# A change to a kernel

A Trainium2 kernel in raw Bass. Each change is traced through the code before it is run; then its result is given, and at the end why.

## The inputs

From the reference program:

~~~python
D_MODEL = 2048
BATCH = 1
SEQ = 256
DEPTH = 1
DEC_BATCH = 8
DEC_SEQ = 1
PAST_LEN = 2048
PAGE_SIZE = 128
HEAD_DIM = 128
H_DN = 8
H_MOBA = 8
W_DN = H_DN * HEAD_DIM
W_MOBA = H_MOBA * HEAD_DIM
W_MIX = W_DN + W_MOBA
CONV_W = 4
CONV_CH = 3 * W_DN
DN_CHUNK = 64
MOBA_BLOCK = 256
MOBA_TOPK = 3
MOBA_Q_CHUNK = 16
N_BUCKETS = 32
MAX_DISTANCE = 128
N_MEM = 256
H_X = 4
W_X = H_X * HEAD_DIM
D_FF = -(-(8 * D_MODEL) // (3 * 256)) * 256
ALPHA = (2 * DEPTH) ** 0.25
BETA_INIT = (8 * DEPTH) ** -0.25
LN_EPS = 1e-5
RMS_EPS = 1e-6
L2_EPS = 1e-6
OFF_ZA = 3 * W_DN
OFF_BA = 4 * W_DN
OFF_AA = OFF_BA + H_DN
OFF_QB = OFF_AA + H_DN
OFF_KB = OFF_QB + W_MOBA
OFF_VB = OFF_KB + W_MOBA
W_IN_COLS = OFF_VB + W_MOBA
kernel_name = 'hybrid_gdn_moba_decoder_step'
~~~

The reference program's inputs, by name, type and shape:

~~~text
x_prompt: float32 [1, 256, 2048]
x_sample: float32 [8, 1, 2048]
cache_k: float32 [1, 160, 128, 8, 128]
cache_v: float32 [1, 160, 128, 8, 128]
cache_mem_k: float32 [1, 8, 256, 4, 128]
cache_mem_v: float32 [1, 8, 256, 4, 128]
state_dn: float32 [1, 8, 8, 128, 128]
state_conv: float32 [1, 8, 3, 3072]
page_table: int32 [8, 16]
mem_prompt: float32 [1, 256, 2048]
w_in: float32 [1, 2048, 7184]
dn_conv_w: float32 [1, 4, 3072]
dn_a_log: float32 [1, 8]
dn_dt_bias: float32 [1, 8]
dn_norm_w: float32 [1, 128]
w_out: float32 [1, 2048, 2048]
rel_bias: float32 [32, 8]
x_wq: float32 [1, 2048, 512]
x_wkv: float32 [1, 2048, 1024]
x_wo: float32 [1, 512, 2048]
ffn_w1: float32 [1, 2048, 11264]
ffn_w2: float32 [1, 5632, 2048]
ln_g: float32 [1, 3, 2048]
ln_b: float32 [1, 3, 2048]
~~~

## The kernel

This version passes the check below. Parts that the changes do not touch are left out, as marked.

~~~python
from contextlib import ExitStack
import math
import numpy as np
import concourse.bass as bass
from concourse import mybir
F32 = mybir.dt.float32
F32R = mybir.dt.float32r
I32 = mybir.dt.int32
U32 = mybir.dt.uint32
ACT = mybir.ActivationFunctionType
ALU = mybir.AluOpType
AXX = mybir.AxisListType.X
ds = bass.ds
P = 128
D_MODEL = 2048
KC = D_MODEL // P
SEQ = 256
NSAMP = 8
T = SEQ + NSAMP
H = 8
HX = 4
N_MEM = 256
PAST = 2048
PAGE = 128
PAGES = PAST // PAGE
BLOCKS = PAST // 256
TOPK = 3
D_FF = 5632
CONV_W = 4
W_IN_COLS = 7184
ALPHA = 2.0 ** 0.25
SCALE = P ** -0.5
LN_EPS, RMS_EPS, L2_EPS = 1e-5, 1e-6, 1e-6
NEG = -1e30
LEVELS = 7
CONV_ROWS = NSAMP * (CONV_W - 1) * 24
OHW = 384
_C = {}
# ... lines 39 to 44 left out
C_COLS = _at
def shape_constants():
    c = np.zeros((P, C_COLS), np.float32)
    def part(name):
        a, w = _C[name]
        return c[:, a:a + w]
# ... lines 51 to 60 left out
    def bucket(d):
        d = np.maximum(d, 0)
        ratio = np.log(np.maximum(d, 16).astype(np.float32) / np.float32(16)) / np.float32(math.log(8))
        large = np.minimum(16 + (ratio.astype(np.float32) * np.float32(16)).astype(np.int32), 31)
        return np.where(d < 16, d, large)
# ... lines 66 to 75 left out
class Steps:
    def __init__(self, sem, names, start=0):
        self.sem, self.start = sem, start
        self.n = len(names)
        self.order = {name: j + 1 for j, name in enumerate(names)}
        assert len(self.order) == self.n, names
    def at(self, name, i=0):
        return i * self.n + (self.start + self.order[name])
    def begin(self, i):
        return i * self.n + self.start
def wait(eng, steps, name, i=0):
    eng.wait_ge(steps.sem, steps.at(name, i))
def build(nc, a, o):
    ctx = ExitStack()
    with ctx:
        def sb(name, shape, dt=F32, stack=ctx):
            return stack.enter_context(nc.sbuf_tensor(name, shape, dt))
        def sem(name):
            return ctx.enter_context(nc.semaphore(name))
        def steps(name, names, start=0):
            return Steps(sem(name), names, start)
        x_scratch = nc.dram_tensor("x_scratch", (2, P, KC, T), F32).ap()
        gr_scratch = nc.dram_tensor("gr_scratch", (H, OHW), F32).ap()
        pid_scratch = nc.dram_tensor("pid_scratch", (64, 8), I32).ap()
        C = sb("C", [P, C_COLS])
        def const(name, rows=P):
            at, w = _C[name]
            return C[0:rows, at:at + w]
# ... lines 104 to 106 left out
        raw = sb("raw", [P, 2, KC, P])
        wh = sb("wh", [P, 2, KC, P], F32R)
        wl = sb("wl", [P, 2, KC, P], F32R)
# ... lines 110 to 130 left out
        brow = sb("brow", [64, 130], stack=mix)
        scores = sb("scores", [P, PAGES, 64], stack=mix)
        pt = sb("pt", [P, 2 * TOPK, 64], stack=mix)
        pown = sb("pown", [P, NSAMP, H], stack=mix)
# ... lines 135 to 138 left out
        s0 = ExitStack()
        mem_h = sb("mem_h", [P, KC, N_MEM], F32R, s0)
        mem_l = sb("mem_l", [P, KC, N_MEM], F32R, s0)
        abh = sb("abh", [P, KC, 16], F32R, s0)
        abl = sb("abl", [P, KC, 16], F32R, s0)
        s0.close()
        pj_flat = pj[:].rearrange("p a n -> p (a n)")
        stage = pj_flat[:, 0:8192].rearrange("p (s n) -> p s n", s=4)
        kv_flat = kv[:].rearrange("p a n -> p (a n)")
        rows = kv_flat[:, 0:1024].rearrange("p (s n) -> p s n", s=8)
        at = 1024
        def small(width, rows_=P):
            nonlocal at
            at += width
            return kv_flat[0:rows_, at - width:at]
        abw = small(KC * 16).rearrange("p (k n) -> p k n", k=KC)
        abt = small(T, 16)
        ab = small(48).rearrange("p (c n) -> p c n", c=3)
        a_log, dt_bias = small(8), small(8)
        y1 = small(24).rearrange("p (c n) -> p c n", c=3)
        y2 = small(24).rearrange("p (c n) -> p c n", c=3)
        y3 = small(24).rearrange("p (c n) -> p c n", c=3)
        gsp = small(64, 8).rearrange("p (b n) -> p b n", b=8)
        bsp = small(64, 8).rearrange("p (b n) -> p b n", b=8)
        relb = small(8, 33)
        relr = small(64, 32).rearrange("p (b n) -> p b n", b=8)
        gr = small(OHW, 8)
        sc = small(CONV_ROWS)
        sc_v = sc.rearrange("p (b j c) -> p j c b", b=NSAMP, j=3)
        ctmp = small(24 * NSAMP).rearrange("p (c b) -> p c b", c=24)
        assert at <= 16 * T
        sA = ExitStack()
        kring = sb("kring", [P, 5, H, P], stack=sA)
        qrow = sb("qrow", [P, H, P], stack=sA)
        qdiag = sb("qdiag", [P, H, P], stack=sA)
        srow = sb("srow", [P, PAGES, H], stack=sA)
        ct = sb("ct", [P, 3, T], stack=sA)
        cs = sb("cs", [P, 2, T], stack=sA)
        rs = sb("rs", [P, 2, T], stack=sA)
        cwi = sb("cwi", [P, CONV_W, 3], stack=sA)
        sA.close()
        sS = ExitStack()
        sraw = sb("sraw", [64, PAST], stack=sS)
        gate = sb("gate", [64, BLOCKS], stack=sS)
        best = sb("best", [64, 8], stack=sS)
        best_i = sb("best_i", [64, 8], U32, sS)
        best_f = sb("best_f", [64, 8], stack=sS)
        ptab_i = sb("ptab_i", [64, PAGES], I32, sS)
        ptab = sb("ptab", [64, PAGES], stack=sS)
        pick_page = sb("pick_page", [64, TOPK, 2, BLOCKS], stack=sS)
        page_f = sb("page_f", [64, 8], stack=sS)
# ... lines 190 to 192 left out
        def four(name, n=4):
            return sb(name, [P, n, P], stack=sB)
# ... lines 195 to 199 left out
        sE = ExitStack()
        logits = sb("logits", [64, PAGES, P], stack=sE)
        probs = sb("probs", [64, TOPK * 256 + 1], stack=sE)
        pstat = sb("pstat", [64, 3], stack=sE)
# ... lines 204 to 224 left out
        V_SLOT = 2 * TOPK * P
# ... lines 226 to 239 left out
        at = 0
        def room(width, rows_=P):
            nonlocal at
            at += width
            return spare[0:rows_, at - width:at]
# ... lines 245 to 263 left out
        psum_g = ctx.enter_context(nc.psum_tensor("psum_g", [P, 2, 512], F32))
        M = ctx.enter_context(nc.psum_tensor("M", [P, 6, 512], F32))
# ... lines 266 to 268 left out
        hi_done, raw_used, mm_done, psum_free = (sem(n) for n in ("hi_done", "raw_used", "mm_done", "psum_free"))
# ... lines 270 to 282 left out
        mk_pe = steps("mk_pe", ["a0", "a1", "a2", "a3"])
        r_pool, r_pe, r_act, r_dve = (steps(f"r_{e}", [name]) for e, name in (
            ("pool", "diag"), ("pe", "qrow"), ("act", "qrow"), ("dve", "scores")))
        a_pe = steps("a_pe", ["norm"])
        a_act = steps("a_act", ["silu_qk", "silu_v", "square", "log", "rsq"], start=1)
# ... lines 288 to 305 left out
        e_out = sem("e_out")
        c_pe = steps("c_pe", ["sk", "tv", "sc", "ub", "pv", "tp", "so", "oo"], start=1)
        c_act = steps("c_act", ["ks", "qs", "vs", "tv", "e0", "e1", "tp"])
        c_dve = steps("c_dve", ["kv", "vm", "u", "dg", "sd", "mx", "uk", "st", "rc", "pn", "pw", "pv", "so", "oo"], start=1)
        slope_in, state_in, state_out, rows_out = ([sem(f"{n}{p}") for p in range(2)] for n in (
            "slope_in", "state_in", "state_out", "rows_out"))
        v_full = [sem(f"v_full{h}") for h in range(H)]
        v_used = sem("v_used")
        turn_stored = sem("turn_stored")
        f_pe = steps("f_pe", ["rms"])
        f_act = steps("f_act", ["sq", "log", "rsq", "hi0", "hi1"])
        f_dve = steps("f_dve", ["ow", "oz", "lo0", "lo1"])
        k_full = [sem(f"k_full{s}") for s in range(5)]
        k_used, k_mult, k4_used = sem("k_used"), sem("k_mult"), sem("k4_used")
        d_resid, x_back = sem("d_resid"), sem("x_back")
        acc_done = sem("acc_done")
        q4 = range(4)
        l_pe = steps("l_pe", ["sum", "var"])
        l_act = steps("l_act", ["mean"] + [f"s{g}" for g in q4] + ["log", "rstd"] + [f"{n}{g}" for g in q4 for n in "ah"])
        l_dve = steps("l_dve", [f"c{g}" for g in q4] + [f"n{g}" for g in q4] + [f"lo{g}" for g in q4])
        xk_full, xv_full = sem("xk_full"), sem("xv_full")
        x_pool = steps("x_pool", [f"qd{b}" for b in range(NSAMP)])
        x_pe = steps("x_pe", ["sc"] + [f"b{b}" for b in q4] + ["pt"] + [f"b{b}" for b in range(4, 8)] +
                     ["rows", "out", "dt", "do"])
        x_act = steps("x_act", ["exp", "pt", "dexp", "dpt", "oh", "osh"])
        x_dve = steps("x_dve", ["mx"] + [f"t{b}" for b in range(3)] + ["rc", "pn"] + [f"t{b}" for b in range(3, 8)] +
# ... lines 332 to 337 left out
        STAGES = {}
        at_unit = 0
        for name, n in (("wkv", 8), ("q", 8), ("a", 32), ("b", 16), ("out", 16), ("xq", 4), ("xo", 4),
                        ("w1a", 32), ("w2a", 16), ("w1b", 32), ("w2b", 16), ("w1c", 24), ("w2c", 16)):
            STAGES[name] = (at_unit // 4, n // 4)
            at_unit += n
        block = ctx.enter_context(nc.Block())
        def load_unit(sp, turn, u, src, nk=KC):
            sp.wait_ge(raw_used, turn * 4 + (u + 1))
            sp.dma_start(raw[:, u % 2, 0:nk], src).then_inc(raw_full[u % 2], 16)
        def upper(act, turn, u, nk=KC):
            act.wait_ge(raw_full[u % 2], turn * 32 + 16 * (u // 2 + 1))
            act.wait_ge(mm_done, turn * 4 + (u + 1))
            nc.scalar.copy(wh[:, u % 2, 0:nk], raw[:, u % 2, 0:nk]).then_inc(hi_done, 1)
        def lower(dve, turn, u, nk=KC):
            dve.wait_ge(hi_done, turn * 4 + (u + 1))
            nc.vector.tensor_tensor(wl[:, u % 2, 0:nk], raw[:, u % 2, 0:nk], wh[:, u % 2, 0:nk].bitcast(F32),
                                    ALU.subtract).then_inc(raw_used, 1)
        def upper_next(act, turn, u, nk=KC):
            upper(act, turn, u + 1, nk) if u < 3 else upper(act, turn + 1, 0, nk)
        def lower_next(dve, turn, u, nk=KC):
            lower(dve, turn, u + 1, nk) if u < 3 else lower(dve, turn + 1, 0, nk)
        def products(pe, out, s, w_at, x_hi, x_lo, nk):
            for k in range(nk):
                hi_w, lo_w = w_at(wh, s, k), w_at(wl, s, k)
                nc.tensor.matmul(out, hi_w, x_hi(k), start=(k == 0), stop=False)
                nc.tensor.matmul(out, hi_w, x_lo(k), start=False, stop=False)
                last = nc.tensor.matmul(out, lo_w, x_hi(k), start=False, stop=(k == nk - 1))
            return last
        def unit(pe, turn, u, x_hi, x_lo, width=T, nk=KC):
            pe.wait_ge(raw_used, turn * 4 + (u + 3))
            pe.wait_ge(psum_free, turn * 4 + (u + 1))
            products(pe, psum_g[:, u % 2, 0:width], u % 2, lambda w, s, k: w[:, s, k],
                     x_hi, x_lo, nk).then_inc(mm_done, 1)
        def unit_done(eng, turn, u):
            eng.wait_ge(mm_done, turn * 4 + (u + 3))
        def unit_slots(pe, turn, u, between):
            pe.wait_ge(raw_used, turn * 4 + (u + 3))
            pe.wait_ge(psum_free, turn * 4 + (u + 1))
            out = psum_g[:, u % 2, 0:T]
            for k in range(KC):
                nc.tensor.matmul(out, wh[:, u % 2, k], xh[:, k], start=(k == 0), stop=False)
                nc.tensor.matmul(out, wh[:, u % 2, k], xl[:, k], start=False, stop=False)
                last = nc.tensor.matmul(out, wl[:, u % 2, k], xh[:, k], start=False, stop=(k == KC - 1))
                if k == KC - 1:
                    last.then_inc(mm_done, 1)
                if k % 2:
                    between(8 * u + k // 2)
        def w_view(w):
            return w.rearrange("(k p) n -> p k n", p=P)
        w_in = w_view(a["w_in"][0])
        XH, XL = (lambda k: xh[:, k]), (lambda k: xl[:, k])
        def settle(eng):
            eng.wait_ge(d_const, 16)
        E_OUT = 16 * 7
        GROUPS = [("w1a", "w2a", 0, 16), ("w1b", "w2b", 16, 16), ("w1c", "w2c", 32, 12)]
        FF = D_FF // P
        END = STAGES["w2c"][0] + STAGES["w2c"][1]
        def mix_room_free(eng):
            wait(eng, f_dve, "lo1")
            eng.wait_ge(turn_stored, 8 + 2)
        SP_HEADS = 5
        def load_values(eng, kind, i, par, heads):
            for h in heads:
                _, pages = nc.values_load_multi_w_load_instructions(
                    pid_scratch[ds(i * 16 + (par * 8 + h), 1), 0:6], engines={kind}, min_val=0,
                    max_val=a["cache_v"].shape[1] - 1)
                eng.wait_ge(v_used, i * 16 + (par * 8 + h + 1))
                for t in range(6):
                    eng.dma_start(v_pages[h][:, t], a["cache_v"][0, ds(pages[t], 1), :, h].rearrange("a t d -> t (a d)"))\
                       .then_inc(v_full[h], 16)
        @block.sync
        def _(sp):
            sp.dma_start(C[:], a["constants"]).then_inc(d_const, 16)
# ... lines 412 to 416 left out
            wkv = w_view(a["x_wkv"][0])
            sp.wait_ge(raw_used, 1)
            for t in range(2):
                sp.dma_start(stage[:, 2 + t], xp[:, t]).then_inc(d_x, 16)
# ... lines 421 to 467 left out
            for u in range(4):
                sp.wait_ge(raw_used, turn * 4 + (u + 1))
                sp.dma_start(raw[:, u % 2].rearrange("p (k c) n -> p k (c n)", c=4), x_wo[:, :, u * 512:(u + 1) * 512])\
                  .then_inc(raw_full[u % 2], 16)
            w1, w2 = w_view(a["ffn_w1"][0]), w_view(a["ffn_w2"][0])
            for s1_, s2_, first, nk in GROUPS:
                turn, n = STAGES[s1_]
                with sp.Fori(0, n) as i:
# ... lines 476 to 478 left out
                with sp.Fori(0, n) as i:
                    for u in range(4):
                        load_unit(sp, i + turn, u, w2[:, first:first + nk, ds((i * 4 + u) * P, P)], nk)
            y = o["y_prompt"][0].rearrange("(t p) d -> p t d", p=P)
            for r in range(4):
# ... lines 484 to 490 left out
            sp.wait_ge(s_out, 64)
        @block.gpsimd
        def _(pool):
            pool.sem_inc(turn_stored, 2)
            nc.gpsimd.memset(ab, 0.0).then_inc(s_pool.sem, 1)
            wait(pool, s_pool, "ab0")
            nc.gpsimd.memset(relb[32:33], NEG).then_inc(s_pool.sem, 1)
            pool.wait_ge(d_small, 64)
            wait(pool, s_pool, "neg")
            nc.gpsimd.tensor_copy(relr, relb[0:32].unsqueeze(1).to_broadcast([32, 8, 8])).then_inc(s_pool.sem, 1)
            wait(pool, s_dve, "lo15")
            wait(pool, s_dve, "xs")
            pool.dma_start(x_scratch[0], xh[:].bitcast(F32)).then_inc(d_xs, 16)
            pool.dma_start(x_scratch[1], xl[:].bitcast(F32)).then_inc(d_xs, 16)
            turn, n = STAGES["a"]
            k_pages = a["cache_k"][0]
            pages = a["page_table"]
            pool.wait_ge(psum_free, 4 * turn + 2)
            def spread(i):
                nc.gpsimd.tensor_tensor(qdiag[:], ident.unsqueeze(1).to_broadcast([P, H, P]),
                                        qb[:, :, ds(i + SEQ, 1)].to_broadcast([P, H, P]),
                                        ALU.mult).then_inc(r_pool.sem, 1)
            def load_page(page, slot, free, at):
                pool.wait_ge(free, at)
                pool.dma_start(kring[:, slot].rearrange("p h d -> p (h d)"),
                               k_pages[ds(page, 1)].rearrange("a t h d -> t (a h d)")).then_inc(k_full[slot], 16)
            def multiply(i, g):
                pool.wait_ge(k_full[3 + g % 2], i * 32 + 16 * (g // 2 + 1))
                page = kring[:, 3 + g % 2]
                nc.gpsimd.tensor_tensor(page, page, qrow[:], ALU.mult).then_inc(k_mult, 1)
            def load_pages(i):
                for g in range(4):
                    _, page = nc.values_load_multi_w_load_instructions(
                        pages[ds(i, 1), 4 * g:4 * g + 4], engines={mybir.EngineType.Pool}, min_val=0,
                        max_val=k_pages.shape[0] - 1)
                    for p in range(3):
                        load_page(page[p], p, k_used, i * 12 + (3 * g + p + 1))
                    load_page(page[3], 3 + g % 2, k4_used, i * 4 + (g + 1))
                    if g == 1:
                        wait(pool, r_act, "qrow", i)
                    if g:
                        multiply(i, g - 1)
                multiply(i, 3)
            def head_tables(i):
                wait(pool, r_pool, "diag", i)
                settle(pool)
                nc.gpsimd.tensor_copy(cwi[:], conv_w[:].rearrange("p j (s h) -> p j s h", s=3)[:, :, :, ds(i, 1)]
                                      .rearrange("p j s a -> p j (s a)")).then_inc(a_pool.sem, 1)
                pool.wait_ge(psum_free, i * 4 + (4 * turn + 5))
                settle(pool)
                nc.gpsimd.tensor_copy(edge[:].rearrange("p (s h) n -> p s h n", s=3)[:, :, ds(i, 1), :]
                                      .rearrange("p s a n -> p s (a n)"),
                                      pj[:, 0:24].rearrange("p (s h) n -> p s h n", s=3)[:, :, ds(i, 1), SEQ - 3:T]
                                      .rearrange("p s a n -> p s (a n)")).then_inc(a_pool.sem, 1)
            spread(0)
            load_pages(0)
            with pool.Fori(0, n - 1) as i:
                wait(pool, r_pe, "qrow", i)
                spread(i + 1)
                head_tables(i)
# ... lines 551 to 555 left out
            turn, n = STAGES["b"]
            def over(row, n=4):
                return row.unsqueeze(1).to_broadcast([P, n, P])
            wait(pool, se_act, "ghc")
            wait(pool, a_dve, "k", 7)
            pool.wait_ge(d_pid, 16)
            with pool.Fori(0, n) as i:
                nc.gpsimd.tensor_tensor(tg[:], over(const("tri")), g_hc[:, ds(i * 2, 2)].rearrange("p h c -> p (h c)")
                                        .unsqueeze(2).to_broadcast([P, 4, P]), ALU.mult).then_inc(b_pool.sem, 1)
                wait(pool, b_pool, "tg", i)
                settle(pool)
                nc.gpsimd.tensor_copy(k2[:].rearrange("p (h c) n -> p h (c n)", c=2),
                                      pj[:, ds(i * 2 + 8, 2), 0:SEQ]).then_inc(b_pool.sem, 1)
                wait(pool, b_pool, "k2", i)
                nc.gpsimd.tensor_tensor(xi[:], over(ident), over(ones), ALU.mult).then_inc(b_pool.sem, 1)
                wait(pool, b_pool, "x", i)
                nc.gpsimd.tensor_tensor(yi[:], over(ident), over(ones), ALU.mult).then_inc(b_pool.sem, 1)
                wait(pool, b_dve, "at0", i)
                for l in lv:
# ... lines 575 to 577 left out
                    mask = C[:, _C["levels"][0] + l * P:_C["levels"][0] + (l + 1) * P]
                    nc.gpsimd.tensor_tensor(cm[l % 2][:], at0[:], over(mask), ALU.mult).then_inc(b_pool.sem, 1)
                wait(pool, b_pool, f"cm{LEVELS - 1}", i)
                wait(pool, b_dve, "sf", i)
# ... lines 582 to 613 left out
        def _(act):
# ... lines 615 to 665 left out
            def by_head(col):
                return M[:, 2, col:col + 16].rearrange("p (h c) -> p h c", c=2)
# ... lines 668 to 679 left out
            act.dma_start(gr_scratch, gr).then_inc(gr_done, 16)
            turn, n = STAGES["q"]
            with act.Fori(0, n) as i:
                for u in range(4):
                    upper_next(act, i + turn, u)
                    unit_done(act, i + turn, u)
                    settle(act)
                    nc.scalar.copy(qb[:, ds(i * 4 + u, 1)].rearrange("p a n -> p (a n)"),
                                   psum_g[:, u % 2, 0:T]).then_inc(psum_free, 1)
            turn, n = STAGES["a"]
            def queries(i):
                wait(act, r_pe, "qrow", i)
                act.wait_ge(k_used, i * 12 + 3)
                act.wait_ge(k4_used, i * 4 + 2)
                nc.scalar.copy(qrow[:].rearrange("p (a h) n -> p a (h n)", a=2), M[:, 0:2]).then_inc(r_act.sem, 1)
            def project(i, u):
                upper_next(act, i + turn, u)
                unit_done(act, i + turn, u)
                settle(act)
                nc.scalar.activation(pj[:, ds(i + 8 * u, 1)].rearrange("p a n -> p (a n)"), psum_g[:, u % 2, 0:T],
                                     ACT.Copy if u < 3 else ACT.Silu).then_inc(psum_free, 1)
            def sum_page(i, g):
                act.wait_ge(k_mult, i * 4 + (g + 1))
                for h in range(H):
                    row = kring[:, 3 + g % 2, h]
                    last = nc.scalar.activation(row, row, ACT.Copy, accum_out=srow[:, 4 * g + 3, h:h + 1])
                last.then_inc(k4_used, 1)
            def convolved(i):
                wait(act, a_dve, "t32", i)
                wait(act, a_dve, "smp", i)
                wait(act, a_pool, "edge", i)
                nc.scalar.activation(cs[:], ct[:, 0:2], ACT.Silu).then_inc(a_act.sem, 1)
                nc.scalar.activation(pj[:, ds(i + 16, 1)].rearrange("p a n -> p (a n)"), ct[:, 2],
                                     ACT.Silu).then_inc(a_act.sem, 1)
                wait(act, a_act, "silu_qk", i)
                nc.scalar.activation(rs[:], cs[:], ACT.Square).then_inc(a_act.sem, 1)
            def norms(i):
                wait(act, a_pe, "norm", i)
                nc.scalar.activation(rs[:], M[:, 2:4, 0:T], ACT.Ln, bias=L2_EPS).then_inc(a_act.sem, 1)
                wait(act, a_act, "log", i)
                nc.scalar.activation(rs[:], rs[:], ACT.Exp, scale=-0.5).then_inc(a_act.sem, 1)
            queries(0)
            for u in range(4):
                project(0, u)
                sum_page(0, u)
            with act.Fori(0, n - 1) as i:
                wait(act, r_dve, "scores", i)
                queries(i + 1)
                project(i + 1, 0)
                convolved(i)
                project(i + 1, 1)
                sum_page(i + 1, 0)
                norms(i)
                project(i + 1, 2)
                sum_page(i + 1, 1)
                project(i + 1, 3)
                sum_page(i + 1, 2)
                sum_page(i + 1, 3)
            convolved(n - 1)
            norms(n - 1)
            for r in range(NSAMP):
                act.dma_start(ptab_i[r * H:(r + 1) * H], a["page_table"][r:r + 1].to_broadcast([H, PAGES])).then_inc(d_ptab, 16)
            wait(act, se_pe, "rows")
            nc.scalar.copy(sraw[:].rearrange("p (g n) -> p g n", g=4), M[0:64, 0:4]).then_inc(se_act.sem, 1)
            nc.scalar.copy(g_hc[:], gates[:, 0:2].rearrange("p c h -> p h c")).then_inc(se_act.sem, 1)
            act.wait_ge(d_ptab, 16 * NSAMP)
            nc.scalar.copy(ptab[:], ptab_i[:]).then_inc(se_act.sem, 1)
            turn, n = STAGES["b"]
            wait(act, a_dve, "k", 7)
            with act.Fori(0, n) as i:
# ... lines 750 to 753 left out
                def evacuate(u):
                    unit_done(act, i + turn, u)
                    settle(act)
                    nc.scalar.copy(kv[:, ds(i * 4 + u, 1)].rearrange("p a n -> p (a n)"),
                                   psum_g[:, u % 2, 0:T]).then_inc(psum_free, 1)
# ... lines 759 to 816 left out
            wait(act, e_dve, "max")
            nc.scalar.activation(probs[:], probs[:], ACT.Exp, bias=pstat[:, 0:1], accum_out=pstat[:, 1:2]).then_inc(e_act.sem, 1)
            wait(act, e_pe, "pt")
            nc.scalar.copy(pt[:].rearrange("p j n -> p (j n)"), M[:, 0, 0:384]).then_inc(e_act.sem, 1)
            wait(act, e_dve, "pown")
            act.wait_ge(e_out, E_OUT)
            with act.Fori(0, 4) as i:
                for par in range(2):
                    j = 2 * i + par
                    def head(x):
                        return x[:, ds(j, 1), 0:SEQ].rearrange("p a n -> p (a n)")
# ... lines 828 to 836 left out
                    nc.scalar.activation(att_p[:, 0, 0:P], M[:, 0, 0:P], ACT.Exp, bias=astat[:, 0, 0:1],
                                         accum_out=astat[:, 1, 0:1]).then_inc(c_act.sem, 1)
                    nc.scalar.activation(att_p[:, 1], M[:, 0, 256:512], ACT.Exp, bias=astat[:, 0, 1:2],
                                         accum_out=astat[:, 1, 1:2]).then_inc(c_act.sem, 1)
                    wait(act, c_pe, "tp", j)
                    nc.scalar.copy(att_pt[:].rearrange("p w n -> p (w n)"), M[:, 1, 0:384]).then_inc(c_act.sem, 1)
# ... lines 843 to 886 left out
            for h in range(HX):
                for t in range(2):
                    w = 2 * h + t
                    ins = nc.scalar.activation(xatt_p[:, w * 256:(w + 1) * 256], M[:, h, t * 256:(t + 1) * 256], ACT.Exp,
                                               bias=xp_stat[:, 0, w:w + 1], accum_out=xp_stat[:, 1, w:w + 1])
            ins.then_inc(x_act.sem, 1)
            wait(act, x_pe, "pt")
            nc.scalar.copy(xatt_pt.rearrange("p (h n) -> p h n", h=HX), M[:, 0:4]).then_inc(x_act.sem, 1)
            wait(act, x_dve, "dmx")
            nc.scalar.activation(xprob, psum_g[0:32, 0, 0:N_MEM], ACT.Exp, bias=xs_stat[:, 0:1],
                                 accum_out=xs_stat[:, 1:2]).then_inc(x_act.sem, 1)
            wait(act, x_pe, "dt")
            nc.scalar.copy(xpt.rearrange("p t n -> p (t n)"), psum_g[:, 1, 0:64]).then_inc(x_act.sem, 1)
# ... lines 900 to 906 left out
            layer_norm(1)
            for s1_, s2_, first, nk in GROUPS:
                turn, n = STAGES[s1_]
                with act.Fori(0, n) as i:
# ... lines 911 to 918 left out
                with act.Fori(0, n - last) as i:
                    for u in range(4):
                        upper_next(act, i + turn, u, nk if last else KC)
                if last:
                    for u in range(3):
                        upper_next(act, turn + n - 1, u, nk)
            layer_norm(2)
            for r in range(4):
                wait(act, y_pe, f"g{2 * r}")
                nc.scalar.copy(y_rows[:, 0, r * 512:(r + 1) * 512], M[:, 2 + 2 * (r % 2)]).then_inc(y_act.sem, 1)
            for half in range(2):
                wait(act, y_pe, f"s{half}")
                nc.scalar.copy(ys_rows[:, half * 1024:(half + 1) * 1024].rearrange("p (b n) -> p b n", b=2),
                               (psum_g[0:8, :] if half == 0 else M[0:8, 0:2])).then_inc(y_act.sem, 1)
        @block.vector
        def _(dve):
            dve.sem_inc(raw_used, 2)
            for done in (b_dve, c_dve):
                dve.sem_inc(done.sem, 1)
            dve.sem_inc(gl_done, 2)
            dve.sem_inc(k_used, 3)
            dve.sem_inc(k4_used, 2)
            for g in range(16):
                wait(dve, s_act, f"hi{g}")
                hi, lo = (mem_h, mem_l) if g < 8 else (xh, xl)
                part = (slice(None), slice(2 * (g % 8), 2 * (g % 8) + 2), slice(0, 256))
                nc.vector.tensor_tensor(lo[part], M[:, g % 4].rearrange("p (c n) -> p c n", c=2),
                                        hi[part].bitcast(F32), ALU.subtract).then_inc(s_dve.sem, 1)
                if g == 7:
                    lower(dve, 0, 0)
            wait(dve, s_act, "sc2")
            nc.vector.tensor_tensor(xl[:, :, SEQ:T], M[:, 4, 0:P].rearrange("p (b c) -> p c b", b=NSAMP),
                                    xh[:, :, SEQ:T].bitcast(F32), ALU.subtract).then_inc(s_dve.sem, 1)
            wait(dve, s_act, "abh")
            nc.vector.tensor_tensor(abl[:], abw, abh[:].bitcast(F32), ALU.subtract).then_inc(s_dve.sem, 1)
            turn, n = STAGES["wkv"]
            with dve.Fori(0, n) as i:
                for u in range(4):
                    lower_next(dve, i, u)
            wait(dve, s_pe, "abt")
            wait(dve, s_pool, "ab0")
# ... lines 960 to 962 left out
            dve.wait_ge(d_small, 64)
            def by_chunk(row):
                return row.unsqueeze(1).to_broadcast([P, 3, H])
            nc.vector.tensor_tensor(y1, ab[:, :, 8:16], by_chunk(dt_bias), ALU.add).then_inc(s_dve.sem, 1)
            wait(dve, s_dve, "y")
# ... lines 968 to 985 left out
                if j:
                    wait(dve, s_dve, "cv0" if j == 1 else "cv1a")
                nc.vector.tensor_tensor(ctmp if j else sconv[:], sc_v[:, j], w, ALU.mult).then_inc(s_dve.sem, 1)
                if j:
                    wait(dve, s_dve, f"cv{j}")
                    nc.vector.tensor_tensor(sconv[:], sconv[:], ctmp, ALU.add).then_inc(s_dve.sem, 1)
            turn, n = STAGES["q"]
            with dve.Fori(0, n) as i:
                for u in range(4):
                    lower_next(dve, i + turn, u)
            turn, n = STAGES["a"]
            head = lambda s, i: pj[:, ds(i + 8 * s, 1)].rearrange("p a n -> p (a n)")
            def score(i, g):
                for p in range(4 * g, 4 * g + 3):
                    dve.wait_ge(k_full[p % 4], i * 64 + 16 * (g + 1))
                    for h in range(H):
                        last = nc.vector.tensor_tensor_reduce(
                            out=kring[:, p % 4, h], in0=kring[:, p % 4, h], in1=qrow[:, h], scale=1.0,
                            scalar=0.0, op0=ALU.mult, op1=ALU.add, accum_out=srow[:, p, h:h + 1])
                    last.then_inc(k_used, 1)
            def keep_scores(i):
                dve.wait_ge(k_used, i * 12 + (12 + 3))
                dve.wait_ge(k4_used, i * 4 + (4 + 2))
                nc.vector.tensor_copy(scores[:, :, ds(i * H, H)], srow[:]).then_inc(r_dve.sem, 1)
            def convolve(i):
                wait(dve, a_pool, "cwi", i)
                dve.wait_ge(psum_free, i * 4 + (4 * turn + 5))
                for s in range(3):
                    nc.vector.tensor_scalar(ct[:, s], head(s, i), cwi[:, 3, s:s + 1], None, ALU.mult).then_inc(a_dve.sem, 1)
                for k in (1, 2, 3):
                    for s in range(3):
                        wait(dve, a_dve, f"t{k - 1}{s}" if k > 1 else f"w{s}", i)
                        nc.vector.scalar_tensor_tensor(ct[:, s, k:SEQ], head(s, i)[:, 0:SEQ - k], cwi[:, 3 - k, s:s + 1],
                                                       ct[:, s, k:SEQ], ALU.mult, ALU.add).then_inc(a_dve.sem, 1)
                nc.vector.tensor_tensor(ct[:, :, SEQ:T], ct[:, :, SEQ:T],
                                        sconv[:].rearrange("p (s h) b -> p s h b", s=3)[:, :, ds(i, 1), :]
                                        .rearrange("p s a b -> p s (a b)"), ALU.add).then_inc(a_dve.sem, 1)
            def normalise(i):
                wait(dve, a_act, "rsq", i)
                nc.vector.scalar_tensor_tensor(head(0, i), cs[:, 0], SCALE, rs[:, 0], ALU.mult, ALU.mult).then_inc(a_dve.sem, 1)
                nc.vector.tensor_tensor(head(1, i), cs[:, 1], rs[:, 1], ALU.mult).then_inc(a_dve.sem, 1)
            wait(dve, r_act, "qrow", 0)
            for u in range(4):
                lower_next(dve, turn, u)
                score(0, u)
            keep_scores(0)
            with dve.Fori(0, n - 1) as i:
                lower_next(dve, i + (turn + 1), 0)
                convolve(i)
                wait(dve, r_act, "qrow", i + 1)
                wait(dve, r_dve, "scores", i)
                score(i + 1, 0)
                lower_next(dve, i + (turn + 1), 1)
                score(i + 1, 1)
                lower_next(dve, i + (turn + 1), 2)
                normalise(i)
                score(i + 1, 2)
                lower_next(dve, i + (turn + 1), 3)
                score(i + 1, 3)
                keep_scores(i + 1)
            convolve(n - 1)
            normalise(n - 1)
            wait(dve, se_act, "rows")
            nc.vector.tensor_reduce(gate[:], sraw[:].rearrange("p (n t) -> p n t", n=BLOCKS), AXX, ALU.add).then_inc(se_dve.sem, 1)
            wait(dve, se_dve, "gate")
            nc.vector.max(best[:], gate[:]).then_inc(se_dve.sem, 1)
            wait(dve, se_dve, "best")
            nc.vector.max_index(best_i[:], best[:], gate[:]).then_inc(se_dve.sem, 1)
            wait(dve, se_dve, "best_i")
            nc.vector.tensor_copy(best_f[:], best_i[:]).then_inc(se_dve.sem, 1)
            wait(dve, se_dve, "best_f")
# ... lines 1057 to 1073 left out
            def bank(b, n=4):
                return M[:, b, 0:n * P].rearrange("p (w n) -> p w n", n=P)
            def over(row, n=4):
                return row.unsqueeze(1).to_broadcast([P, n, P])
            with dve.Fori(0, n) as i:
                def by_w(table):
                    return table[:, ds(i * 2, 2)].rearrange("p h c -> p (h c)").unsqueeze(2).to_broadcast([P, 4, P])
                def second(table):
                    return table[:, ds(i * 2, 2), 1:2].to_broadcast([P, 2, P])
                def odd(x):
                    return x.rearrange("p (h c) n -> p h c n", c=2)[:, :, 1]
                def vec(ins):
                    ins.then_inc(b_dve.sem, 1)
# ... lines 1087 to 1165 left out
            with dve.Fori(0, 4) as i:
                for par in range(2):
                    j = 2 * i + par
                    def samp(at):
                        return smp[:, at:at + 8, ds(j, 1)].rearrange("p h a -> p (h a)")
                    def table(x):
                        return x[:, ds(j, 1)].rearrange("p a h -> p (a h)")
                    def wide(col):
                        return col.unsqueeze(2).to_broadcast([P, H, P])
# ... lines 1175 to 1218 left out
            def add_to_acc(i, m, src):
                dve.wait_ge(acc_done, m + (17 * i + 1))
                nc.vector.tensor_tensor(acc[:], acc[:], src, ALU.add).then_inc(acc_done, 1)
            def clear_acc(i):
                if i:
                    wait(dve, l_act, "mean", i - 1)
                nc.vector.memset(acc[:], 0.0).then_inc(acc_done, 1)
# ... lines 1226 to 1262 left out
            dve.wait_ge(xk_full, 16 * NSAMP)
            def score(b):
                wait(dve, x_pe, f"b{b}")
                for t in range(2):
                    for h in range(HX):
                        last = nc.vector.tensor_tensor_reduce(
                            out=xk_rows[:, b, t, h], in0=xk_rows[:, b, t, h], in1=M[:, 4 + b % 2, h * P:(h + 1) * P],
                            scale=1.0, scalar=0.0, op0=ALU.mult, op1=ALU.add, accum_out=xs_col[:, t, 4 * b + h:4 * b + h + 1])
                last.then_inc(x_dve.sem, 1)
# ... lines 1272 to 1330 left out
                def onto_residual(i, u, m, nk_next):
                    if nk_next:
                        lower_next(dve, i + turn, u, nk_next)
                    unit_done(dve, i + turn, u)
                    nc.vector.scalar_tensor_tensor(m, m, ALPHA if s2_ == "w2a" else 1.0, psum_g[:, u % 2, 0:T], ALU.mult,
                                                   ALU.add).then_inc(psum_free, 1)
# ... lines 1337 to 1354 left out
        def _(pe):
# ... lines 1356 to 1379 left out
            products(pe, M[0:16, 0, 0:T], 0, lambda w, s, k: (abh if w is wh else abl)[:, k], XH, XL,
                     KC).then_inc(s_pe.sem, 1)
            wait(pe, s_act, "abt")
            nc.tensor.transpose(M[:, 1, 0:16], abt[:, 0:P], ident[0:16, 0:16])
# ... lines 1384 to 1401 left out
            def spread(i):
                wait(pe, r_pool, "diag", i)
                for half in range(2):
                    last = nc.tensor.matmul(M[:, half], ones, qdiag[:, 4 * half:4 * half + 4].rearrange("p h n -> p (h n)"),
                                            start=True, stop=True)
                last.then_inc(r_pe.sem, 1)
            def norms(i):
                wait(pe, a_act, "square", i)
                for s in range(2):
                    last = nc.tensor.matmul(M[:, 2 + s, 0:T], ones, rs[:, s], start=True, stop=True)
                last.then_inc(a_pe.sem, 1)
# ... lines 1413 to 1415 left out
            with pe.Fori(0, n - 1) as i:
                wait(pe, r_act, "qrow", i)
                spread(i + 1)
                unit(pe, i + (turn + 1), 0, XH, XL)
# ... lines 1420 to 1423 left out
            norms(n - 1)
            wait(pe, r_dve, "scores", 7)
            pe.wait_ge(a_act.sem, a_act.begin(8))
            for page in range(PAGES):
# ... lines 1428 to 1431 left out
            with pe.Fori(0, n) as i:
                def each(out, lhs, rhs, ws=range(4)):
                    for w in ws:
                        last = nc.tensor.matmul(out(w), lhs(w), rhs(w), start=True, stop=True)
                    last.then_inc(b_pe.sem, 1)
                def col(bank, w, at=0):
                    return M[:, bank, at + w * P:at + (w + 1) * P]
                def delta(slot):
                    if slot == 0:
                        wait(pe, b_pool, "tg", i)
# ... lines 1442 to 1580 left out
            def layer_norm(i):
                pe.wait_ge(acc_done, 17 * (i + 1))
                nc.tensor.matmul(M[:, 0, 0:T], ones, acc[:], start=True, stop=True).then_inc(l_pe.sem, 1)
                for g in q4:
                    wait(pe, l_act, f"s{g}", i)
                    for k in range(4 * g, 4 * g + 4):
                        last = nc.tensor.matmul(M[:, 1, 0:T], ones, xt[:, k], start=(k == 0), stop=(k == KC - 1))
                last.then_inc(l_pe.sem, 1)
# ... lines 1589 to 1605 left out
            def spread(b):
                wait(pe, x_pool, f"qd{b}")
                if b >= 2:
                    wait(pe, x_dve, f"t{b - 2}")
                nc.tensor.matmul(M[:, 4 + b % 2], ones, xq_diag[:, b % 2].rearrange("p h n -> p (h n)"), start=True,
                                 stop=True).then_inc(x_pe.sem, 1)
# ... lines 1612 to 1647 left out
            for u in range(4):
                pe.wait_ge(raw_used, turn * 4 + (u + 3))
                pe.wait_ge(psum_free, turn * 4 + (u + 1))
                for c in range(4):
# ... lines 1652 to 1656 left out
            for s1_, s2_, first, nk in GROUPS:
                turn, n = STAGES[s1_]
                with pe.Fori(0, n) as i:
                    for u in range(4):
                        unit(pe, i + turn, u, XH, XL)
                pe.wait_ge(gl_done, first + nk + 2)
                turn, n = STAGES[s2_]
                with pe.Fori(0, n) as i:
# ... lines 1665 to 1681 left out
_IN = ["x_prompt", "x_sample", "cache_k", "cache_v", "cache_mem_k", "cache_mem_v", "state_dn", "state_conv",
       "page_table", "mem_prompt", "w_in", "dn_conv_w", "dn_a_log", "dn_dt_bias", "dn_norm_w", "w_out", "rel_bias",
       "x_wq", "x_wkv", "x_wo", "ffn_w1", "ffn_w2", "ln_g", "ln_b"]
_OUT = [("y_prompt", (1, SEQ, D_MODEL)), ("y_sample", (NSAMP, 1, D_MODEL)),
# ... lines 1686 to 1690 left out
def kernel(**inputs):
# ... lines 1692 to 1698 left out
    for name, x in arrays.items():
        a[name] = nc.dram_tensor(name, x.shape, mybir.dt.from_np(x.dtype), kind="ExternalInput").ap()
    o = {name: nc.dram_tensor("out_" + name, shape, F32, kind="ExternalOutput").ap() for name, shape in _OUT}
# ... lines 1702 to 1705 left out
~~~

## The check

Each version is built for the chip and then run in the instruction-level simulator with its race detector on. The run must end, and the outputs must be finite and agree with the reference within bounds. A version can fail by a data race, a semaphore race, a deadlock, NaN or inf, wrong values, a read of memory that it has not written, or a refusal by the build. The simulator fills memory that was never written with NaN and refuses most reads of bytes that still belong to an earlier tile. The race detector takes semaphore waits and drains, with what follows from them, as order. Queue order serves between TensorE's matmuls and transposes, except in the row-tile case below; on another engine it does not order a compute instruction's write after an earlier compute instruction's read, whatever the distance. It also counts as data races, when nothing orders them, two engines on one PSUM bank and 32-partition quadrant, reads included; two matmuls from different row tiles of one tiling mode into one bank and quadrant; and two Pool instructions in which different Q7 cores both read or both write the same 16 partitions, the cores being counted from each operand's start partition. A wait on an engine's compute instruction covers its earlier compute instructions. Most reads of SBUF or PSUM bytes last written under another tensor's name are refused, padding included.

## Change 1, to the kernel above

~~~diff
--- before.py
+++ after.py
@@ -168,7 +168,7 @@
         ctmp = small(24 * NSAMP).rearrange("p (c b) -> p c b", c=24)
         assert at <= 16 * T
         sA = ExitStack()
-        kring = sb("kring", [P, 5, H, P], stack=sA)
+        kring = sb("kring", [P, 4, H, P], stack=sA)
         qrow = sb("qrow", [P, H, P], stack=sA)
         qdiag = sb("qdiag", [P, H, P], stack=sA)
         srow = sb("srow", [P, PAGES, H], stack=sA)
@@ -315,8 +315,8 @@
         f_pe = steps("f_pe", ["rms"])
         f_act = steps("f_act", ["sq", "log", "rsq", "hi0", "hi1"])
         f_dve = steps("f_dve", ["ow", "oz", "lo0", "lo1"])
-        k_full = [sem(f"k_full{s}") for s in range(5)]
-        k_used, k_mult, k4_used = sem("k_used"), sem("k_mult"), sem("k4_used")
+        k_full = [sem(f"k_full{s}") for s in range(4)]
+        k_used = sem("k_used")
         d_resid, x_back = sem("d_resid"), sem("x_back")
         acc_done = sem("acc_done")
         q4 = range(4)
@@ -349,9 +349,10 @@
             act.wait_ge(raw_full[u % 2], turn * 32 + 16 * (u // 2 + 1))
             act.wait_ge(mm_done, turn * 4 + (u + 1))
             nc.scalar.copy(wh[:, u % 2, 0:nk], raw[:, u % 2, 0:nk]).then_inc(hi_done, 1)
-        def lower(dve, turn, u, nk=KC):
-            dve.wait_ge(hi_done, turn * 4 + (u + 1))
-            nc.vector.tensor_tensor(wl[:, u % 2, 0:nk], raw[:, u % 2, 0:nk], wh[:, u % 2, 0:nk].bitcast(F32),
+        def lower(eng, turn, u, nk=KC):
+            eng.wait_ge(hi_done, turn * 4 + (u + 1))
+            eng.wait_ge(raw_used, turn * 4 + (u + 2))
+            (eng).tensor_tensor(wl[:, u % 2, 0:nk], raw[:, u % 2, 0:nk], wh[:, u % 2, 0:nk].bitcast(F32),
                                     ALU.subtract).then_inc(raw_used, 1)
         def upper_next(act, turn, u, nk=KC):
             upper(act, turn, u + 1, nk) if u < 3 else upper(act, turn + 1, 0, nk)
@@ -396,6 +397,7 @@
         def mix_room_free(eng):
             wait(eng, f_dve, "lo1")
             eng.wait_ge(turn_stored, 8 + 2)
+        POOL_LOWER = ()
         SP_HEADS = 5
         def load_values(eng, kind, i, par, heads):
             for h in heads:
@@ -510,27 +512,17 @@
                 nc.gpsimd.tensor_tensor(qdiag[:], ident.unsqueeze(1).to_broadcast([P, H, P]),
                                         qb[:, :, ds(i + SEQ, 1)].to_broadcast([P, H, P]),
                                         ALU.mult).then_inc(r_pool.sem, 1)
-            def load_page(page, slot, free, at):
-                pool.wait_ge(free, at)
-                pool.dma_start(kring[:, slot].rearrange("p h d -> p (h d)"),
-                               k_pages[ds(page, 1)].rearrange("a t h d -> t (a h d)")).then_inc(k_full[slot], 16)
-            def multiply(i, g):
-                pool.wait_ge(k_full[3 + g % 2], i * 32 + 16 * (g // 2 + 1))
-                page = kring[:, 3 + g % 2]
-                nc.gpsimd.tensor_tensor(page, page, qrow[:], ALU.mult).then_inc(k_mult, 1)
             def load_pages(i):
                 for g in range(4):
                     _, page = nc.values_load_multi_w_load_instructions(
                         pages[ds(i, 1), 4 * g:4 * g + 4], engines={mybir.EngineType.Pool}, min_val=0,
                         max_val=k_pages.shape[0] - 1)
-                    for p in range(3):
-                        load_page(page[p], p, k_used, i * 12 + (3 * g + p + 1))
-                    load_page(page[3], 3 + g % 2, k4_used, i * 4 + (g + 1))
-                    if g == 1:
-                        wait(pool, r_act, "qrow", i)
-                    if g:
-                        multiply(i, g - 1)
-                multiply(i, 3)
+                    for p in range(4):
+                        pool.wait_ge(k_used, i * PAGES + (4 * g + p + 1))
+                        pool.dma_start(kring[:, p].rearrange("p h d -> p (h d)"),
+                                       k_pages[ds(page[p], 1)].rearrange("a t h d -> t (a h d)")).then_inc(k_full[p], 16)
+                    if g in POOL_LOWER:
+                        lower(pool, i + turn, g + 1)
             def head_tables(i):
                 wait(pool, r_pool, "diag", i)
                 settle(pool)
@@ -689,8 +681,7 @@
             turn, n = STAGES["a"]
             def queries(i):
                 wait(act, r_pe, "qrow", i)
-                act.wait_ge(k_used, i * 12 + 3)
-                act.wait_ge(k4_used, i * 4 + 2)
+                act.wait_ge(k_used, i * PAGES + 4)
                 nc.scalar.copy(qrow[:].rearrange("p (a h) n -> p a (h n)", a=2), M[:, 0:2]).then_inc(r_act.sem, 1)
             def project(i, u):
                 upper_next(act, i + turn, u)
@@ -698,12 +689,6 @@
                 settle(act)
                 nc.scalar.activation(pj[:, ds(i + 8 * u, 1)].rearrange("p a n -> p (a n)"), psum_g[:, u % 2, 0:T],
                                      ACT.Copy if u < 3 else ACT.Silu).then_inc(psum_free, 1)
-            def sum_page(i, g):
-                act.wait_ge(k_mult, i * 4 + (g + 1))
-                for h in range(H):
-                    row = kring[:, 3 + g % 2, h]
-                    last = nc.scalar.activation(row, row, ACT.Copy, accum_out=srow[:, 4 * g + 3, h:h + 1])
-                last.then_inc(k4_used, 1)
             def convolved(i):
                 wait(act, a_dve, "t32", i)
                 wait(act, a_dve, "smp", i)
@@ -721,20 +706,14 @@
             queries(0)
             for u in range(4):
                 project(0, u)
-                sum_page(0, u)
             with act.Fori(0, n - 1) as i:
-                wait(act, r_dve, "scores", i)
                 queries(i + 1)
                 project(i + 1, 0)
                 convolved(i)
                 project(i + 1, 1)
-                sum_page(i + 1, 0)
                 norms(i)
                 project(i + 1, 2)
-                sum_page(i + 1, 1)
                 project(i + 1, 3)
-                sum_page(i + 1, 2)
-                sum_page(i + 1, 3)
             convolved(n - 1)
             norms(n - 1)
             for r in range(NSAMP):
@@ -936,8 +915,7 @@
             for done in (b_dve, c_dve):
                 dve.sem_inc(done.sem, 1)
             dve.sem_inc(gl_done, 2)
-            dve.sem_inc(k_used, 3)
-            dve.sem_inc(k4_used, 2)
+            dve.sem_inc(k_used, 4)
             for g in range(16):
                 wait(dve, s_act, f"hi{g}")
                 hi, lo = (mem_h, mem_l) if g < 8 else (xh, xl)
@@ -995,17 +973,16 @@
                     lower_next(dve, i + turn, u)
             turn, n = STAGES["a"]
             head = lambda s, i: pj[:, ds(i + 8 * s, 1)].rearrange("p a n -> p (a n)")
-            def score(i, g):
-                for p in range(4 * g, 4 * g + 3):
-                    dve.wait_ge(k_full[p % 4], i * 64 + 16 * (g + 1))
+            def score(i, pages_):
+                for p in pages_:
+                    dve.wait_ge(k_full[p % 4], i * 64 + 16 * (p // 4 + 1))
                     for h in range(H):
                         last = nc.vector.tensor_tensor_reduce(
                             out=kring[:, p % 4, h], in0=kring[:, p % 4, h], in1=qrow[:, h], scale=1.0,
                             scalar=0.0, op0=ALU.mult, op1=ALU.add, accum_out=srow[:, p, h:h + 1])
                     last.then_inc(k_used, 1)
             def keep_scores(i):
-                dve.wait_ge(k_used, i * 12 + (12 + 3))
-                dve.wait_ge(k4_used, i * 4 + (4 + 2))
+                dve.wait_ge(k_used, i * PAGES + (PAGES + 4))
                 nc.vector.tensor_copy(scores[:, :, ds(i * H, H)], srow[:]).then_inc(r_dve.sem, 1)
             def convolve(i):
                 wait(dve, a_pool, "cwi", i)
@@ -1026,22 +1003,25 @@
                 nc.vector.tensor_tensor(head(1, i), cs[:, 1], rs[:, 1], ALU.mult).then_inc(a_dve.sem, 1)
             wait(dve, r_act, "qrow", 0)
             for u in range(4):
-                lower_next(dve, turn, u)
-                score(0, u)
+                if u not in POOL_LOWER:
+                    lower_next(dve, turn, u)
+                score(0, range(4 * u, 4 * u + 4))
             keep_scores(0)
             with dve.Fori(0, n - 1) as i:
                 lower_next(dve, i + (turn + 1), 0)
                 convolve(i)
                 wait(dve, r_act, "qrow", i + 1)
                 wait(dve, r_dve, "scores", i)
-                score(i + 1, 0)
-                lower_next(dve, i + (turn + 1), 1)
-                score(i + 1, 1)
-                lower_next(dve, i + (turn + 1), 2)
+                score(i + 1, range(0, 4))
+                if 1 not in POOL_LOWER:
+                    lower_next(dve, i + (turn + 1), 1)
+                score(i + 1, range(4, 8))
+                if 2 not in POOL_LOWER:
+                    lower_next(dve, i + (turn + 1), 2)
                 normalise(i)
-                score(i + 1, 2)
+                score(i + 1, range(8, 12))
                 lower_next(dve, i + (turn + 1), 3)
-                score(i + 1, 3)
+                score(i + 1, range(12, 16))
                 keep_scores(i + 1)
             convolve(n - 1)
             normalise(n - 1)
~~~

### Trace

1. The hunks in order:
   - `kring` shrinks from 5 to 4 slots (20 KiB to 16 KiB per partition).
   - `k_full` becomes 4 semaphores; `k_mult` and `k4_used` go.
   - `lower` takes `eng`, adds a wait on `raw_used`, and calls `(eng).tensor_tensor`.
   - `POOL_LOWER = ()` is new.
   - Pool's `load_page` and `multiply` go; `load_pages` loads four pages per group, gated by `k_used`.
   - ACT's `queries` waits on `k_used` only; `sum_page` and the wait on `r_dve` "scores" go.
   - DVE primes `k_used` with 4, scores all 16 pages, and `keep_scores` waits on `k_used` only.

2. Slot reuse. Page number N = 16i + 4g + p waits `k_used >= N + 1`. Priming gives 4 and DVE adds one per page, so N = 0..3 pass at once. N = 4 needs 5, one page scored, which is page 0, the last user of slot 0. Head 3's page 5 is N = 53: it needs 54, so 50 pages are scored, 0..49, and N − 4 = 49. The last, N = 127, needs 128: 124 scored, through page 123. Each increment sits on the eighth reduce of a page and covers the seven before it, so the load follows every read and in-place write of the slot.

3. Arrival. DVE waits `k_full[p % 4] >= i * 64 + 16 * (p // 4 + 1)`. A slot gets four loads a head, 64 increments. Head 0, p = 13: slot 1, 64, the fourth load. Head 7, p = 15: 448 + 64 = 512 = 32 loads × 16. Could a later load fill an earlier count? The next load into a slot waits for the scoring of the previous one, so only one is in flight per semaphore. That agrees with the Trainium skill's DMA page, which asks for one semaphore per in-flight slot and the full 16.

4. `qrow` overwrite. ACT's `queries(i)` waits `k_used >= 16i + 4`, which means all heads below i are scored. For i = 0 the primed 4 suffices; for i = 7, 116 = 4 + 112. Pool no longer reads `qrow`, so its removed reader needs no wait. DVE still waits `r_act` "qrow" before scoring. The PSUM read of `M[:, 0:2]` keeps its `r_pe` wait, and `spread(i + 1)` on TensorE keeps `r_act` i.

5. `srow`. Did the removed ACT wait on "scores" protect anything else? It stood before ACT's `accum_out` writes to `srow`, which are gone. DVE now writes every column; `keep_scores(i)` waits 16i + 20, exactly all pages of head i. Before the next head, `wait(dve, r_dve, "scores", i)` holds the writes back. All 128 columns, 16 pages by 8 heads, get a value.

6. Other orders the removed Pool waits may have carried. `head_tables(i)` writes `cwi`, which `convolve(i - 1)` reads. Lines 551 to 555, between the head loop's `head_tables(i)` and stage b, are left out, presumably holding `load_pages(i + 1)`. With that placement, Pool has passed `k_used >= 16i + 16`, meaning 12 pages of head i are scored; DVE scores those after `convolve(i - 1)`, so its reads are covered. `qdiag` is guarded by `r_pe` "qrow". `edge` reads `pj` before `convolved` via `a_pool` "edge", unchanged.

7. `lower`'s added wait. For global unit n = 4·turn + u it needs `raw_used >= n + 2`. Priming is 2 and each earlier lower adds 1, so after n lowers the value is n + 2. First call n = 0: 2, primed. `load_unit` wants n + 1 and `unit` n + 3, consistent with that count. DVE is the only caller because `POOL_LOWER` is empty; every `in POOL_LOWER` test is false and each `not in` true, so units 1 to 3 and the next 0 are all lowered. The wait is met by its own engine's earlier increments and cannot hang.

8. `(eng).tensor_tensor`: `eng` is the block's DVE handle. The handles serve elsewhere for engine operations (`act.dma_start`, `dve.sem_inc`). Operands are unchanged SBUF tiles in Vector's reach. No operand rule shifts.

9. Deadlock. Trip i: DVE's first `lower_next` needs `upper` in `project(i + 1, 0)`, after `queries(i + 1)`. That needs k_used = 16i + 20, reached before `keep_scores(i)`, and `spread(i + 1)` on PE, which needs Pool past `load_pages(i)`, whose last wait is 16i + 16: also reached. Then `convolve(i)` needs `cwi` and three projections of head i, both earlier. ACT's `convolved(i)` needs that convolve and `edge`; neither waits on scoring head i + 1. `lower_next` 1 and 2 need `project(i + 1, 1)` and `(i + 1, 2)`; the latter follows `norms(i)`, fed by PE after "square". `normalise(i)` needs "rsq", already issued before `project(i + 1, 2)`. No edge returns.

10. Shared space. The sA tensors move down 4096 bytes after `kring`: they end at 16384 + 4096 + 4096 + 512 + 3168 + 2112 + 2112 + 48 = 32528, inside the earlier `mem_h`/`mem_l` 32 KiB. Those serve stage wkv, and Pool begins only at `psum_free >= 4 * turn + 2`, after stage q. Every sA tensor is written whole under its own name before it is read: `ct` over T, `cs` and `rs` from ACT, `cwi` from Pool.

11. Later tenants. `ptab_i` (near byte 8300, `kring` slot 2) is filled by ACT's DMAs after `norms(7)`. `convolved(7)` waits "t32" of head 7, which DVE issues after `keep_scores(7)`, so all scoring is covered. `sraw` waits `se_pe` "rows". Pool's `tg` waits "ghc" and `a_dve` "k" 7, which close ACT's and DVE's use of the sA tensors at whatever offset. TensorE's last read of `rs` precedes ACT's `norms`.

12. Leftover names. No printed line still uses `k4_used`, `k_mult` or `sum_page`; an unseen use cannot be judged.

13. Weighing: no fault was found on the printed lines. The riskiest new access is Pool's DMA into a slot that DVE scored in place, closed by `k_used >= i * PAGES + (4 * g + p + 1)`; next comes the `qrow` overwrite, closed by `i * PAGES + 4`. The forecast is a pass with slower DVE work.

Verdict before the run: it passes the check (chance of passing: 91 in 100).

### Result

The version passed the check.

## Why change 1 passed

A near version failed with a data race:

~~~text
RaceCondition: Single-core race (core 0)
WRITE(wl) without proper synchronization with prior op WRITE(wl) which is Pool instruction #37, but this WRITE is only synchronized with Pool instructions through #30.
Prior Instruction I-2196 :  PL TensorTensor wait:S[raw_used]>=R[Pool_tmp_2193] out=[dt.float32r@wl_set+2048:[[4096, 128], [1, 2048]]] in=[dt.float32@raw_set+2048:[[4096, 128], [1, 2048]], dt.float32@wh_set+2048:[[4096, 128], [1, 2048]]] op=AluOpType.subtract  update:S[raw_used]++1
[cut]
~~~

From that version to this one:

~~~diff
--- before.py
+++ after.py
@@ -398,5 +398,5 @@
             wait(eng, f_dve, "lo1")
             eng.wait_ge(turn_stored, 8 + 2)
-        POOL_LOWER = (0,2,)
+        POOL_LOWER = ()
         SP_HEADS = 5
         def load_values(eng, kind, i, par, heads):
~~~

With `POOL_LOWER = ()`, DVE is the only printed caller of `lower`. The most fragile place is the ownership of `wl`: each unit must be lowered once, with one `raw_used` increment. The guard `if g in POOL_LOWER:` is always false on Pool and every `not in` test on DVE is true. The added `raw_used` wait is then met by DVE's own earlier increments.

In the near version, `(0,2,)` makes Pool run `lower(pool, i + turn, g + 1)` for units 1 and 3. Both use slot 1, which matches `wl_set+2048` in the message. In the head loop, however, DVE's first `lower_next(dve, i + (turn + 1), 0)` has no guard. It also lowers unit 1, with the same thresholds on `hi_done` and `raw_used`, so neither writer waits for the other. The prior write's register wait fits the loop. The message names only the Pool write; the DVE `lower_next` as partner is likely. The rule comes from the check: two engines' writes need order by semaphores or drains.

The page ring holds separately: `i * PAGES + (4 * g + p + 1)` lets a load in only after the slot's previous page was scored, and `queries` waits for `i * PAGES + 4`. The simulator pass settles nothing about the chip.

The trace in hindsight. The forecast was right. Step 7 decided it: `POOL_LOWER` is empty, so DVE alone lowers every unit and the added wait is met by its own increments. Steps 2 to 5 close the ring, `qrow` and `srow`; their counts recompute, such as 124 pages scored before N = 127 loads. No count is false, but steps 2 to 6 and 9 call trip i of the page ring head i: `pages[ds(i, 1), 4 * g:4 * g + 4]` reads the page-table row of sample i, and each page holds all eight heads. Step 6 rested on a guess at the left-out lines, "presumably holding `load_pages(i + 1)`", and step 9's chain through Pool used the same order. Steps 10 and 11 assumed scopes starting at one base. The result finds no race or deadlock there in the simulator, without confirming those placements. The trace did not remark that the loop's `lower_next` for units 1 and the next 0 carry no guard, a weakness that stays inert while the tuple is empty.

To carry over. When a change lets a tuple choose which engine does a step, check every call site, loop and first trip alike, for the matching guard, and then read the tuple's value to see whether the unguarded call has a second writer.
